# A change to a kernel

A Trainium2 kernel in raw Bass. Each change is traced through the code before it is run; then its result is given, and at the end why.

## The inputs

From the reference program:

~~~python
D_MODEL = 2048
BATCH = 1
SEQ = 256
DEPTH = 1
NUM_MIXERS = 2
N_GLA_LAYERS = (DEPTH + NUM_MIXERS - 1) // NUM_MIXERS
N_GDN_LAYERS = DEPTH // NUM_MIXERS
EPS = 1e-6
CHUNK = 64
PLE_DIM = 256
D_FF = ((8 * D_MODEL + 3 * 256 - 1) // (3 * 256)) * 256
GLA_HEADS = 4
GLA_DK = D_MODEL // (2 * GLA_HEADS)
GLA_DV = D_MODEL // GLA_HEADS
GLA_KEY_DIM = GLA_HEADS * GLA_DK
GLA_VAL_DIM = GLA_HEADS * GLA_DV
GLA_GATE_RANK = 16
GLA_GATE_NORM = 16.0
GLA_PROJ = 2 * GLA_KEY_DIM + 2 * GLA_VAL_DIM + 2 * GLA_GATE_RANK
GDN_QK_HEADS = D_MODEL // 128
GDN_V_HEADS = 2 * GDN_QK_HEADS
GDN_DK = 128
GDN_DV = 128
GDN_KEY_DIM = GDN_QK_HEADS * GDN_DK
GDN_VAL_DIM = GDN_V_HEADS * GDN_DV
GDN_CONV_DIM = 2 * GDN_KEY_DIM + GDN_VAL_DIM
CONV_W = 5
GDN_PROJ = GDN_CONV_DIM + GDN_VAL_DIM + 4 * GDN_V_HEADS
HEAD_DIM = 64
A_HEADS = 8
A_WIDTH = A_HEADS * HEAD_DIM
CHUNK_2 = 128
B_WIDTH = 768
CONV_WIDTH = 3
DILATION_PATTERNS = ((128, 1), (512, 4), (2048, 16))
D_FF_2 = 4 * D_MODEL
def setup_inputs(seed=0):
    out = dict(first_inputs(seed))
    for name, value in second_inputs(seed + 1).items():
        if name != "x":
            out[name + "_2"] = value
    return out
def setup_inputs(seed=0):
    import zlib
    import numpy as np
    out = dict(_drawn_inputs(seed))
    spreads = {}
    factors = {'ple_norm': 5.79,
     'attn_norm_2': 2.733,
     'q_norm_2': 44.828,
     'k_norm_2': 42.734,
     'mlp_norm_2': 11.393,
     'sgu_b_2': 4.743}
    for name, (base, spread) in spreads.items():
        noise = np.random.default_rng([zlib.crc32(name.encode()), seed]).standard_normal(out[name].shape)
        drawn = base * np.exp(spread * noise) if base else spread * noise
        out[name] = __import__('jax').numpy.asarray(drawn.astype(out[name].dtype))
    for name, factor in factors.items():
        out[name] = (out[name] * factor).astype(out[name].dtype)
    return out
~~~

## The kernel

This version passes the check below. Parts that the changes do not touch are left out, as marked.

~~~python
import numpy as np
import concourse.bass as bass
from concourse import mybir
from contextlib import ExitStack
F32 = mybir.dt.float32
F32R = mybir.dt.float32r
U32 = mybir.dt.uint32
ALU = mybir.AluOpType
ACT = mybir.ActivationFunctionType
AX = mybir.AxisListType
P = 128
T = 256
D = 2048
DT = D // P
EPS = 1e-6
RING = 8
KP = DT // 2
GLA_H = 4
GLA_U = 8
DV_T = 4
LEVELS = [1, 2, 4, 8, 16, 32, 64, 128]
FFN_HALVES = [24, 20]
MLP_HALF = 32
HD = 64
C_H = 12
N_IN2 = 44
Q0, K0, V0, AV0, AU0, BC0, BX0, BB0 = 0, 6, 12, 18, 22, 26, 32, 38
NEG = -1.0e38
OUT2_ORDER = [0, 1, 2, 3, 10, 11, 12, 13, 4, 5, 6, 7, 14, 15, 8, 9]
GAINS = ["mixer", "ffn", "ple", "final", "attn2", "mlp2"]
class Stage:
    def __init__(self, name, k, groups, u, slot0, group0):
        self.name, self.k, self.groups, self.u = name, k, groups, u
        self.kp = k // 2
        self.slot0, self.group0 = slot0, group0
        self.iters = groups // u
        self.body_slots = u * self.kp
# ... lines 38 to 44 left out
    stages, slot, group = {}, RING, 0
    for name, k, groups, u in order:
# ... lines 47 to 51 left out
STAGES, N_SLOTS = plan()
def build(nc, A, out):
    st = STAGES
    with ExitStack() as ctx:
        def sb(name, shape, dt=F32, where=ctx):
            return where.enter_context(nc.sbuf_tensor(name, shape, dt))
        def sem(name):
            return ctx.enter_context(nc.semaphore(name))
# ... lines 60 to 64 left out
            xs = sb("xs", [P, DT, 2, T], F32R, where=place)
# ... lines 66 to 74 left out
        ones = sb("ones", [P, P])
# ... lines 76 to 78 left out
        half = sb("half", [P, 2, T])
        total = sb("total", [P, 2, T])
        scaled = sb("scaled", [P, 2, T])
# ... lines 82 to 92 left out
        root_tables = sb("root_tables", [P, 16])
        with ExitStack() as gla:
            cum = sb("cum", [P, 2, GLA_U, T], where=gla)
            dec = sb("dec", [P, 2, GLA_U, T], where=gla)
            qk_dec = sb("qk_dec", [P, 2, GLA_U, T], where=gla)
            qk = sb("qk", [P, 2, GLA_U, T], where=gla)
# ... lines 99 to 127 left out
        ps = ctx.enter_context(nc.psum_tensor("ps", [P, 8, 512], F32))
# ... lines 129 to 131 left out
        slots_used = sem("slots_used")
        half_ready = sem("half_ready")
# ... lines 134 to 136 left out
        tile_ready = sem("tile_ready")
        silu_done = sem("silu_done")
        prod_done = sem("prod_done")
        h_done = sem("h_done")
        sq_ready = sem("sq_ready")
        sq_added = sem("sq_added")
        norm_sum = sem("norm_sum")
        norm_ms = sem("norm_ms")
        norm_root = sem("norm_root")
        norm_done = sem("norm_done")
        sq_step = sem("sq_step")
        x_loaded = [sem(f"x_loaded{c}") for c in range(4)]
        gains_loaded = sem("gains_loaded")
        ones_loaded = sem("ones_loaded")
        x_again = sem("x_again")
        consts = sem("consts")
        late_consts = sem("late_consts")
        out_stored = sem("out_stored")
        act_step = sem("act_step")
        dve_step = sem("dve_step")
        x_sq = sem("x_sq")
        lr_done = sem("lr_done")
        lr_half = sem("lr_half")
        lr_ready = sem("lr_ready")
        gk_done = sem("gk_done")
        gk_read = sem("gk_read")
        ls_step = sem("ls_step")
        ls_ready = sem("ls_ready")
        vt_done = sem("vt_done")
        vt_read = sem("vt_read")
        s_done = sem("s_done")
        s_read = sem("s_read")
        cum_ready = sem("cum_ready")
        q_arg = sem("q_arg")
        k_arg = sem("k_arg")
        dec_exp = sem("dec_exp")
        dec_ready = sem("dec_ready")
        o_done = sem("o_done")
        o_read = sem("o_read")
        rh_ready = sem("rh_ready")
# ... lines 177 to 213 left out
        N_CONST = 9
        block = ctx.enter_context(nc.Block())
        def wait(eng, s, n):
            if not isinstance(n, int) or n > 0:
                eng.wait_ge(s, n)
        def first_time(it):
            return isinstance(it, int) and it == 0
        def iterate(eng, n, body):
            body(0)
            if n > 1:
                with eng.Fori(1, n) as it:
                    body(it)
        tiles_before = {"qk": 16}
# ... lines 227 to 237 left out
        def _(sp):
            def turn(t):
                for c in range(RING // 2):
                    wait(sp, lo_ready, RING * (t - 1) + 2 * c + 2)
                    sp.dma_start(raw[:, 2 * c:2 * c + 2], A["stream"][RING // 2 * t + c]).then_inc(raw_loaded[c], 16)
            sp.dma_start(ones[:], A["ones"]).then_inc(ones_loaded, 16)
            turn(0)
            for dst, src in ((ident, "ident"), (w_up, "w_up"), (b_gate, "b_gate"), (out_gain, "out_gain"), (masks, "masks"),
# ... lines 246 to 250 left out
            for j in range(DT):
                sp.wait_ge(evict_done, e0 + j + 1)
                sp.dma_start(out[:, j], h[:, j]).then_inc(out_stored, 16)
            sp.wait_ge(out_stored, 16 * DT)
        def through_in2(eng, body):
            body(0)
            with eng.Fori(1, 3) as it:
                body(it)
            for it in range(3, st["in2"].iters):
                body(it)
        def in2_group(s, it, u):
            return it * s.u + u if s.name == "in2" and isinstance(it, int) else -1
        def y_tile(k):
            return 22 + k if k < 10 else 6 + k
        def causal3():
            return causal[:].rearrange("p (a i) -> p a i", a=1).broadcast_to([P, 8, P])
        @block.tensor
        def _(pe):
            def slot(n, r, kp, moving, banks, first, last):
                pe.wait_ge(lo_ready, n + 1)
                for a in range(2):
                    x = moving(2 * kp + a)
                    for b, bank in enumerate(banks):
                        w = slice(b * P, (b + 1) * P)
                        pe.matmul(ps[:, bank, :], w_hi[:, r, a, w], x.rearrange("p a t -> p (a t)"),
                                  start=first and a == 0, stop=last and a == 1, skip_group_check=True)
                        mm = pe.matmul(ps[:, bank, 0:T], w_lo[:, r, a, w], x[:, 0],
                                       start=False, stop=last and a == 1, skip_group_check=True)
                mm.then_inc(slots_used, 1)
            def groups(s, it, moving, needs=(), norm_of_input=None, after=None):
                for u in range(s.u):
                    wait(pe, sum_done, 2 * (s.group0 + it * s.u + u - 1))
                    for kp in range(s.kp):
                        if first_time(it) and u == 0:
                            for at, s_, count in needs:
                                if at == kp:
                                    pe.wait_ge(s_, count)
                        local = u * s.kp + kp
                        slot(s.slot0 + it * s.body_slots + local, local % RING, kp, moving,
                             [2 * (u % 2), 2 * (u % 2) + 1], kp == 0, kp == s.kp - 1)
                        if first_time(it) and (u, kp) == (0, 5) and norm_of_input is not None:
                            norm_of_input()
                    if after is not None:
                        after(u)
            def stage(name, moving, needs=(), norm_of_input=None):
                iterate(pe, st[name].iters, lambda it: groups(st[name], it, moving, needs, norm_of_input))
            def norm(k, cols):
                def go():
                    pe.wait_ge(sq_added, k)
                    for c in range(cols):
                        mm = pe.matmul(ps[:, 4, c * T:(c + 1) * T], ones[:], sq_sum[:, c], start=True, stop=True,
                                       skip_group_check=True)
                    mm.then_inc(norm_sum, 1)
                return go
            def x_norm(c):
                pe.wait_ge(x_sq, 4 * c + 4)
                for j in range(4 * c, 4 * c + 4):
                    mm = pe.matmul(ps[:, 4, 0:T], ones[:], cum[:, j // 8, j % 8], start=j == 0, stop=j == DT - 1,
                                   skip_group_check=True)
                return mm
            for c in range(4):
                for kp in (2 * c, 2 * c + 1):
                    pe.wait_ge(tile_ready, 2 * kp + 2)
                    slot(kp, kp, kp, lambda k: xs[:, k], [5], kp == 0, kp == KP - 1)
                if c == 0:
                    pe.wait_ge(ones_loaded, 16)
                else:
                    x_norm(c - 1)
            x_norm(3).then_inc(norm_sum, 1)
            groups(st["qk"], 0, lambda k: xs[:, k])
            pe.wait_ge(consts, 16 * N_CONST)
            pe.wait_ge(lr_ready, 1)
            for n in range(8):
                wait(pe, gk_read, n - 3)
                for c in range(2):
                    z, u = (2 * n + c) // GLA_U, (2 * n + c) % GLA_U
                    mm = pe.matmul(ps[:, 4 + n % 4, c * T:(c + 1) * T], w_up[:, z, u], lr_t[0:32], start=True,
                                   stop=True, skip_group_check=True)
                mm.then_inc(gk_done, 1)
            with pe.Fori(1, st["qk"].iters) as it:
                groups(st["qk"], it, lambda k: xs[:, k])
            def scores(lv):
                src, cross = qk if lv == 0 else qk_dec, lv == len(LEVELS)
                if lv:
                    pe.wait_ge(dec_ready, 2 * lv)
                for hp in range(2):
                    pe.wait_ge(s_read, 2 * lv + hp - 1) if lv else pe.wait_ge(gk_read, 8)
                    for hh in range(2):
                        for jt in range(2):
# ... lines 340 to 346 left out
            def turn_v(g):
                pe.wait_ge(evict_done, 2 * (st["v"].group0 + g) + 2)
                pe.wait_ge(vt_read, g) if g else pe.wait_ge(gk_read, 8)
                for tt in range(2):
                    for b in range(2):
                        mm = pe.transpose(ps[:, 7, (2 * tt + b) * P:(2 * tt + b + 1) * P], scaled[:, b, tt * P:(tt + 1) * P],
                                          ident[:])
                mm.then_inc(vt_done, 1)
            for n in range(len(LEVELS)):
                def after(u, n=n):
                    if 1 <= 2 * n + u <= 8:
                        turn_v(2 * n + u - 1)
                    if n == 0 and u == 0:
                        pe.wait_ge(evict_done, 2 * st["v"].group0)
                        scores(0)
                    if u == 1:
                        scores(n + 1)
                groups(st["v" if n < 4 else "og"], n % 4, lambda k: xs[:, k], after=after)
            def ple_groups(first_g, last_g):
                s = st["ple_proj"]
                for g in range(first_g, last_g):
                    pe.wait_ge(sum_done, 2 * (s.group0 + g - 1))
                    slot(s.slot0 + g, g, 0, lambda k: p_split[:, k], [2 * (g % 2), 2 * (g % 2) + 1], True, True)
# ... lines 370 to 373 left out
            for n in range(8):
                wait(pe, o_read, n - 3)
                for c in range(2):
                    dv = 2 * n + c
# ... lines 378 to 383 left out
            pe.wait_ge(o_read, 8)
            pe.wait_ge(o_sq_sum, 3 * GLA_H)
            for hd in range(GLA_H):
                n = hd * DV_T
                for tt in range(2):
                    mm = pe.matmul(ps[:, 6, tt * GLA_H + hd:tt * GLA_H + hd + 1],
                                   cum[:, n // 8, n % 8, tt * P:(tt + 1) * P], ones[:, 0:1], start=True, stop=True,
                                   skip_group_check=True)
            mm.then_inc(norm_sum, 1)
            ple_groups(5, 7)
            pe.wait_ge(rh_ready, 1)
# ... lines 395 to 411 left out
            def head_squares():
                pe.wait_ge(qk_sq, 2)
                for tt in range(2):
                    for j in range(12):
                        mm = pe.matmul(ps[:, 4, tt * 24 + 2 * j:tt * 24 + 2 * j + 2], sq_qk[:, j, tt * P:(tt + 1) * P],
                                       head_pair[:], start=True, stop=True, skip_group_check=True)
                mm.then_inc(hs_done, 1)
            def head_rstd(n):
                wait(pe, qn_ready, 2 * (n - 2))
                for c in range(2):
                    for tt in range(2):
                        r = r_wide[:, tt, 4 * n + 2 * c:4 * n + 2 * c + 2].rearrange("p a b -> p (a b)")
                        mm = pe.matmul(ps[:, 4 + n % 3, c * T + tt * P:c * T + (tt + 1) * P], r, ident[:],
                                       start=True, stop=True, skip_group_check=True)
                mm.then_inc(rb_done, 1)
            def turn_v2(n):
                pe.wait_ge(evict_done, 2 * st["in2"].group0 + V0 + 2 * n + 2)
                wait(pe, v2_read, n)
                for tt in range(2):
                    for b in range(2):
                        mm = pe.transpose(ps[:, 7, (2 * tt + b) * P:(2 * tt + b + 1) * P],
                                          proj[:, V0 + 2 * n + b, tt * P:(tt + 1) * P], ident[:])
                mm.then_inc(v2_done, 1)
            def head_scores(hd):
                pe.wait_ge(qn_ready, 12)
                wait(pe, sc_read, 2 * (hd - 2))
                j, rows = hd // 2, slice(HD * (hd % 2), HD * (hd % 2) + HD)
                for tt in range(2):
                    mm = pe.matmul(ps[:, 4 + hd % 3, tt * T:(tt + 1) * T], proj[rows, Q0 + j, tt * P:(tt + 1) * P],
                                   proj[rows, K0 + j], start=True, stop=True, skip_group_check=True)
                mm.then_inc(sc_done, 1)
            def gating(n):
                pe.wait_ge(wm_ready, 1)
                pe.wait_ge(v2_read, 5)
                wait(pe, ya_sum, n)
                for c in range(2):
                    mm = pe.matmul(ps[:, 7, c * T:(c + 1) * T], v2_nat[:, c, 768 + n * P:768 + (n + 1) * P],
                                   sgu_wt[:, 2 * n:2 * n + 2].rearrange("p a i -> p (a i)"), start=True, stop=True,
                                   skip_group_check=True)
                mm.then_inc(ya_done, 1)
            def turn_weights(hd):
                pe.wait_ge(sc_read, 2 * C_H)
                pe.wait_ge(pw_ready, 2 * (hd + 1))
                wait(pe, pt_read, hd - 1)
                for s_ in range(2):
                    for tt in range(2):
                        mm = pe.transpose(ps[:, 4 + hd % 2, s_ * T + tt * P:s_ * T + (tt + 1) * P],
                                          prob[:, hd, tt, s_ * P:(s_ + 1) * P], ident[:])
                mm.then_inc(pt_done, 1)
            def weighted_v(j):
                pe.wait_ge(pt_read, 2 * j + 2)
                wait(pe, yc_lo, j)
                for g in (2 * j, 2 * j + 1):
                    for s_ in range(2):
                        mm = pe.matmul(ps[HD * (g % 2):HD * (g % 2) + HD, 6, 0:T], v2_nat[:, s_, g * HD:(g + 1) * HD],
                                       prob_t[:, g % 2, s_], start=s_ == 0, stop=s_ == 1, skip_group_check=True)
                mm.then_inc(yc_done, 1)
# ... lines 469 to 502 left out
        def tile_no(s, it, u, b):
            return 2 * (s.group0 + it * s.u + u) + b
        def tile_of(s, it, u, b):
            if hidden.get(s.name) == "swiglu":
                return 2 * (it * (s.u // 2) + u // 2) + b
            return 2 * (it * s.u + u) + b
        def slots_body(s, it, split, finish, before, extra=None):
# ... lines 510 to 523 left out
        def slots_loop(eng, s, split, finish, before, extra=None):
            iterate(eng, s.iters, lambda it: slots_body(s, it, split, finish, before, extra if first_time(it) else None))
        @block.scalar
        def _(act):
            def split(n, r, turn):
                if r % 2 == 0:
                    act.wait_ge(raw_loaded[r // 2], 16 * (turn + 1))
                wait(act, slots_used, n - RING + 1)
                act.activation(w_hi[:, r], raw[:, r], ACT.Copy).then_inc(hi_ready, 1)
            def second(s, it, u, b):
                e, j = tile_no(s, it, u, b), tile_of(s, it, u, b)
                kind = hidden.get(s.name)
                if kind == "swiglu" and u % 2 == 0:
                    act.wait_ge(evict_done, e + 1)
                    act.activation(act_gate[:, b], scaled[:, b], ACT.Silu).then_inc(silu_done, 1)
                elif kind:
                    act.wait_ge(prod_done, prods[s.name] + j + 1)
                    act.wait_ge(consts, 16 * N_CONST)
                    act.activation(acts[:, j, 0], prod[:, b], ACT.Copy).then_inc(x_hi_ready, 1)
                elif s.name in residual:
                    added, gain = residual[s.name]
                    act.wait_ge(evict_done, e + 1)
                    wait(act, sq_added, added + j - 1)
                    act.wait_ge(consts, 16 * N_CONST)
                    act.activation(xs[:, j, 0], h[:, j], ACT.Copy, scale=gains[:, gain, j]).then_inc(x_hi_ready, 1)
                    act.activation(sq[:, b, 0], h[:, j], ACT.Square).then_inc(sq_ready, 1)
                elif in2_group(s, it, u) >= BB0 // 2:
                    act.wait_ge(prod_done, conv_prods + j - BB0 + 1)
                    act.activation(acts[:, y_tile(4 + j - BB0), 0], prod[:, b], ACT.Copy).then_inc(x_hi_ready, 1)
                elif s.name == "ple_gate":
                    act.wait_ge(evict_done, e + 1)
                    act.activation(act_gate[:, b], scaled[:, b], ACT.Sigmoid).then_inc(silu_done, 1)
            def third(s, it, u, b):
                if s.name == "ple_gate":
                    j = tile_of(s, it, u, b)
                    act.wait_ge(h_done, j + 1)
                    wait(act, sq_added, 32 + j - 1)
                    act.wait_ge(consts, 16 * N_CONST)
                    act.activation(acts[:, j, 0], h[:, j], ACT.Copy, scale=gain_fa[:, j]).then_inc(x_hi_ready, 1)
                    act.activation(sq[:, b, 0], h[:, j], ACT.Square)
                    act.activation(sq[:, b, 1], h[:, j], ACT.Square, scale=gains[:, 3, j]).then_inc(sq_ready, 1)
            def halves(s, it, u, b):
                act.wait_ge(slots_used, s.slot0 + (it * s.u + u + 1) * s.kp)
                wait(act, sum_done, tile_no(s, it, u, b) - 1)
                act.activation(half[:, b], ps[:, 2 * (u % 2) + b, T:2 * T], ACT.Copy).then_inc(half_ready, 1)
            def finish(s, it, u, step):
                if step < 2:
                    halves(s, it, u, step)
                if 1 <= step < 3:
                    second(s, it, u, step - 1)
                if step == 3:
                    third(s, it, u, 0)
                    third(s, it, u, 1)
            def square_root(n):
                act.wait_ge(norm_ms, n)
                act.activation(root[:], ms[:], ACT.Sqrt).then_inc(norm_root, 1)
            def norm_root_at(n, u, kp):
                if (u, kp) == (1, 0):
                    act.activation(root_tables[:, n:n + 1], ones[:, 0:1], ACT.Sqrt)
                if (u, kp) == (1, 2):
                    square_root(n)
            def stage(name, before, extra=None):
                slots_loop(act, st[name], split, finish, st[before] if before else None, extra)
            def yc_split(j):
                act.wait_ge(yc_done, j + 1)
                act.activation(acts[:, y_tile(10 + j), 0], ps[:, 6, 0:T], ACT.Copy).then_inc(yc_hi, 1)
            act.dma_start(gains[:], A["gains"]).then_inc(gains_loaded, 16)
            for c in range(4):
                act.dma_start(h[:, 4 * c:4 * c + 4], A["x"][:, 4 * c:4 * c + 4]).then_inc(x_loaded[c], 16)
            act.wait_ge(gains_loaded, 16)
            for c in range(4):
                act.wait_ge(x_loaded[c], 16)
                for j in range(4 * c, 4 * c + 4):
                    act.activation(xs[:, j, 0], h[:, j], ACT.Copy, scale=gains[:, 0, j]).then_inc(x_hi_ready, 1)
                for r in (2 * c, 2 * c + 1):
                    split(r, r, 0)
            def during_qk(it, u, kp):
                if (it, u, kp) == (0, 0, 1):
                    square_root(1)
                if (it, u, kp) == (0, 0, 4):
                    act.wait_ge(slots_used, RING)
                    act.activation(half[:, 0], ps[:, 5, T:2 * T], ACT.Copy).then_inc(lr_half, 1)
                if it == 2 and kp == 2:
                    act.wait_ge(ls_step, u + 1)
                    act.activation(dec[:, u], dec[:, u], ACT.Exp, scale=-1.0).then_inc(act_step, 1)
                if it == 2 and kp == 3:
                    act.wait_ge(act_step, u + 1)
                    act.activation(dec[:, u], dec[:, u], ACT.Ln, bias=1.0).then_inc(ls_ready, 1)
            def during_v_og(n, u, kp):
                if u == 0 and kp in (3, 6):
                    part = 0 if kp == 3 else 1
                    act.wait_ge(k_arg if part else q_arg, n + 1)
                    act.activation(dec[:, part], dec[:, part], ACT.Exp, scale=1.0 / 16).then_inc(dec_exp, 1)
                if (n, u, kp) == (len(LEVELS) - 1, 1, 5):
                    act.wait_ge(dec_ready, 2 * len(LEVELS))
                    act.dma_start(p_raw[:], A["p"]).then_inc(late_consts, 16)
                g = 2 * n + u - 2
                if kp == 7 and 0 <= g < 8:
                    act.wait_ge(vt_done, g + 1)
                    act.activation(v_nat[:, :, 2 * g * P:(2 * g + 2) * P],
                                   ps[:, 7].rearrange("p (a c) -> p a c", a=2), ACT.Copy).then_inc(vt_read, 1)
            for it in range(4):
                slots_body(st["qk"], it, split, finish, None, lambda u, kp: during_qk(it, u, kp))
# ... lines 627 to 630 left out
            for r in range(RING):
                split(s.slot0 + r, r, s.slot0 // RING)
                if r == 0:
                    act.wait_ge(late_consts, 16)
                    act.activation(p_split[:, :, 0], p_raw[:], ACT.Copy).then_inc(p_hi, 1)
                if r >= 4:
                    finish(st["og"], st["og"].iters - 1, 1, r - 4)
            def ple_halves(g):
                act.wait_ge(slots_used, s.slot0 + g + 1)
                act.wait_ge(sum_done, 2 * (s.group0 + g))
                act.activation(half[:], ps[:, 2 * (g % 2):2 * (g % 2) + 2, T:2 * T], ACT.Copy).then_inc(half_ready, 2)
            for g in range(4):
                ple_halves(g)
# ... lines 644 to 652 left out
            ple_halves(4)
            act.wait_ge(og_used, DT)
            act.dma_start(h[:], A["x"]).then_inc(x_again, 16)
            act.wait_ge(norm_ms, 2)
            act.activation(small[:, 2, 0:8], small[:, 1, 0:8], ACT.Sqrt).then_inc(norm_root, 1)
            for g in (5, 6):
                ple_halves(g)
            def y_hi(u, kp):
                if u == 0 and kp < GLA_H:
                    tiles = slice(kp * DV_T, (kp + 1) * DV_T)
                    if kp == 2:
                        act.wait_ge(slots_used, s.slot0 + RING)
                    act.wait_ge(y_ready, kp + 1)
                    act.activation(acts[:, tiles, 0], y[:, tiles], ACT.Copy).then_inc(y_hi_ready, 1)
                if (u, kp) == (0, 0):
                    ple_halves(7)
# ... lines 669 to 730 left out
        def cut(x, size):
            return x.rearrange("p u (n b s) -> p (u n) b s", b=2, s=size)
        def references(f, b, size):
            pairs = GLA_U * T // (2 * size)
            return (f[:, :, 0, size - 1:size].broadcast_to([P, pairs, size]),
                    b[:, :, 1, 0:1].broadcast_to([P, pairs, size]))
# ... lines 737 to 744 left out
                def two(i):
                    for b in range(2):
                        k = done + i * 2 + b
                        pool.wait_ge(sq_ready, k + 1)
                        wait(pool, sq_added, k)
                        pool.tensor_tensor(sq_sum[:, 0:cols], sq_sum[:, 0:cols], sq[:, b, 0:cols], ALU.add)\
                            .then_inc(sq_added, 1)
# ... lines 752 to 783 left out
        def _(dve):
            steps = [0]
            def link(ins):
                steps[0] += 1
                ins.then_inc(dve_step, 1)
                dve.wait_ge(dve_step, steps[0])
            def split(n, r, turn):
                dve.wait_ge(hi_ready, n + 1)
                dve.tensor_tensor(w_lo[:, r], raw[:, r], w_hi[:, r].bitcast(F32), ALU.subtract).then_inc(lo_ready, 1)
            def add_halves(s, it, u, b):
                e = tile_no(s, it, u, b)
                dve.wait_ge(half_ready, e + 1)
                wait(dve, evict_done, e - 1)
                dve.tensor_tensor(total[:, b], ps[:, 2 * (u % 2) + b, 0:T], half[:, b], ALU.add).then_inc(sum_done, 1)
                dve.wait_ge(sum_done, e + 1)
                return e
            targets = {"qk": qk, "v": None, "og": h}
            def first(s, it, u, b):
# ... lines 802 to 818 left out
                elif hidden.get(name) == "swiglu" and u % 2 == 0:
                    dve.tensor_tensor(scaled[:, b], total[:, b], rs[:], ALU.mult).then_inc(evict_done, 1)
                elif hidden.get(name) == "swiglu":
                    dve.tensor_tensor(gate[:, b], total[:, b], rs[:], ALU.mult).then_inc(evict_done, 1)
                    dve.wait_ge(evict_done, e + 1)
                    dve.wait_ge(silu_done, prods[name] + j + 1)
                    wait(dve, tile_ready, tiles_in(name) + j - 1)
                    dve.tensor_tensor(prod[:, b], gate[:, b], act_gate[:, b], ALU.mult).then_inc(prod_done, 1)
                elif hidden.get(name) == "relu2":
                    dve.tensor_tensor(scaled[:, b], total[:, b], rs[:], ALU.mult).then_inc(evict_done, 1)
                    dve.wait_ge(evict_done, e + 1)
                    wait(dve, tile_ready, tiles_in(name) + j - 1)
                    dve.scalar_tensor_tensor(out=prod[:, b], in0=scaled[:, b], scalar=0.0, in1=scaled[:, b],
                                             op0=ALU.max, op1=ALU.mult).then_inc(prod_done, 1)
                elif name == "ple_gate":
                    dve.tensor_tensor(scaled[:, b], total[:, b], rs[:], ALU.mult).then_inc(evict_done, 1)
                elif name == "out2":
                    dve.scalar_tensor_tensor(out=scaled[:, b], in0=h[:, j], scalar=gains[:, 3, j],
                                             in1=rs_final[:], op0=ALU.mult, op1=ALU.mult).then_inc(h_done, 1)
                    dve.wait_ge(h_done, 16 + j + 1)
                    dve.tensor_tensor(h[:, j], scaled[:, b], total[:, b], ALU.add).then_inc(evict_done, 1)
                else:
                    dve.tensor_tensor(h[:, j], h[:, j], total[:, b], ALU.add).then_inc(evict_done, 1)
            def tiles_in(name):
                return tiles_before[name]
            def then(s, it, u, b):
# ... lines 845 to 848 left out
                if kind:
                    dve.wait_ge(x_hi_ready, tiles_in(s.name) + j + 1)
                    dve.tensor_tensor(acts[:, j, 1], prod[:, b], acts[:, j, 0].bitcast(F32), ALU.subtract)\
                        .then_inc(tile_ready, 1)
                elif s.name in residual:
                    dve.wait_ge(x_hi_ready, tiles_in(s.name) + j + 1)
                    dve.scalar_tensor_tensor(out=xs[:, j, 1], in0=h[:, j], scalar=gains[:, residual[s.name][1], j],
                                             in1=xs[:, j, 0].bitcast(F32), op0=ALU.mult, op1=ALU.subtract)\
                        .then_inc(tile_ready, 1)
                elif in2_group(s, it, u) >= BB0 // 2:
                    dve.wait_ge(x_hi_ready, tiles_in("in2") + j - BB0 + 1)
                    y = y_tile(4 + j - BB0)
                    dve.tensor_tensor(acts[:, y, 1], prod[:, b], acts[:, y, 0].bitcast(F32), ALU.subtract)\
                        .then_inc(tile_ready, 1)
                elif s.name == "ple_gate":
                    dve.wait_ge(silu_done, 44 + j + 1)
                    dve.tensor_tensor(prod[:, b], act_gate[:, b], ple_val[:, j], ALU.mult).then_inc(prod_done, 1)
                    dve.wait_ge(prod_done, 44 + j + 1)
                    dve.tensor_tensor(h[:, j], h[:, j], prod[:, b], ALU.add).then_inc(h_done, 1)
            def last(s, it, u, b):
                if s.name == "ple_gate":
                    j = tile_of(s, it, u, b)
                    dve.wait_ge(x_hi_ready, tiles_in(s.name) + j + 1)
                    dve.scalar_tensor_tensor(out=acts[:, j, 1], in0=h[:, j], scalar=gain_fa[:, j],
                                             in1=acts[:, j, 0].bitcast(F32), op0=ALU.mult, op1=ALU.subtract)\
                        .then_inc(tile_ready, 1)
            def finish(s, it, u, step):
                if step < 2:
                    first(s, it, u, step)
                else:
                    then(s, it, u, step - 2)
                if step == 3:
                    last(s, it, u, 0)
                    last(s, it, u, 1)
            def stage(name, before, extra=None):
                slots_loop(dve, st[name], split, finish, st[before] if before else None, extra)
            def newton(out_, r, x, tmp):
                link(dve.reciprocal(out_, r))
                link(dve.tensor_tensor(tmp, out_, out_, ALU.mult))
                link(dve.scalar_tensor_tensor(out=tmp, in0=tmp, scalar=-0.5, in1=x, op0=ALU.mult, op1=ALU.mult))
                link(dve.scalar_tensor_tensor(out=out_, in0=tmp, scalar=1.5, in1=out_, op0=ALU.add, op1=ALU.mult))
            def norm_begin(k):
                dve.wait_ge(norm_sum, k)
                dve.tensor_scalar(ms[:], ps[:, 4, 0:T], 1.0 / D, EPS, ALU.mult, ALU.add).then_inc(norm_ms, 1)
            def norm_end(k, dst):
                dve.wait_ge(norm_root, k)
                newton(dst, root[:], ms[:], newt[:])
            def norm_hook(k, sums=None):
                def go(u, kp):
                    if (u, kp) == (1, 1):
                        norm_begin(sums or k)
                    if (u, kp) == (1, 3):
                        norm_end(k, rs[:])
                return go
            dve.wait_ge(gains_loaded, 16)
            link(dve.tensor_tensor(gain_fa[:], gains[:, 3], gains[:, 4], ALU.mult))
            for c in range(4):
                for j in range(4 * c, 4 * c + 4):
                    dve.wait_ge(x_hi_ready, j + 1)
                    dve.scalar_tensor_tensor(out=xs[:, j, 1], in0=h[:, j], scalar=gains[:, 0, j],
                                             in1=xs[:, j, 0].bitcast(F32), op0=ALU.mult, op1=ALU.subtract)\
                        .then_inc(tile_ready, 1)
                for r in (2 * c, 2 * c + 1):
                    split(r, r, 0)
            cumf = cum[:].rearrange("p a b t -> p (a b) t")
            bgf = b_gate[:].rearrange("p a b -> p (a b)")
            def during_qk(it, u, kp):
                if (it, u, kp) == (0, 0, 0):
                    norm_begin(1)
                if (it, u, kp) == (0, 0, 2):
                    norm_end(1, rs[:])
                if (it, u, kp) == (1, 0, 0):
                    dve.wait_ge(consts, 16 * N_CONST)
                if (it, u, kp) == (0, 0, 4):
                    dve.wait_ge(lr_half, 1)
                    link(dve.tensor_tensor(total[:, 0], ps[:, 5, 0:T], half[:, 0], ALU.add))
                    dve.tensor_tensor(lr_t[:], total[:, 0], rs[:], ALU.mult).then_inc(lr_ready, 1)
                    dve.wait_ge(lr_ready, 1)
                if it == 1 and kp < 4:
                    n = 4 * u + kp
                    dve.wait_ge(gk_done, n + 1)
                    for c in range(2):
                        ins = dve.tensor_scalar(cumf[:, 2 * n + c], ps[:, 4 + n % 4, c * T:(c + 1) * T],
                                                bgf[:, 2 * n + c:2 * n + c + 1], None, ALU.add)
                    ins.then_inc(gk_read, 1)
                if it == 2 and kp == 1:
                    dve.wait_ge(gk_read, 8)
                    dve.scalar_tensor_tensor(out=dec[:, u], in0=cum[:, u], scalar=-1.0, in1=cum[:, u], op0=ALU.mult,
                                             op1=ALU.max).then_inc(ls_step, 1)
                if it == 3 and kp == 0:
                    dve.wait_ge(ls_ready, u + 1)
                    link(dve.scalar_tensor_tensor(out=dec[:, u], in0=cum[:, u], scalar=0.0, in1=dec[:, u], op0=ALU.min,
                                                  op1=ALU.subtract))
                    if u == 0:
                        link(dve.memset(qk_dec[:, 0, 0], 1.0))
                    else:
                        link(dve.memset(cum[:, 1, :, 0:1], 0.0))
                if it == 3 and kp in (1, 2, 3, 7):
                    for c in range(2 * (min(kp, 4) - 1), 2 * min(kp, 4)):
                        if u == 0:
                            ins = dve.tensor_tensor_scan(cum[:, 0, c], qk_dec[:, 0, 0], dec[:, 0, c], 0.0, ALU.mult, ALU.add)
                        else:
                            ins = dve.tensor_tensor_scan(cum[:, 1, c, 1:T], qk_dec[:, 0, 0, 1:T], dec[:, 1, c, 0:T - 1],
                                                         0.0, ALU.mult, ALU.add)
                    if (u, kp) == (1, 7):
                        ins.then_inc(cum_ready, 1)
                        dve.wait_ge(cum_ready, 1)
                    else:
                        link(ins)
            def scores_out(lv):
                for hp in range(2):
                    dve.wait_ge(s_done, 2 * lv + hp + 1)
                    wait(dve, s_read, 2 * lv + hp)
                    for hh in range(2):
                        hd = 2 * hp + hh
# ... lines 964 to 972 left out
            def during_v_og(n, u, kp):
# ... lines 974 to 976 left out
                if (u, kp) == (0, 0):
                    wait(dve, dec_ready, 2 * n)
                    dve.tensor_tensor(dq[:, :, 1], f[:, :, 1], ref_f, ALU.subtract)
                if (u, kp) == (0, 1):
# ... lines 981 to 983 left out
                if u == 1 and kp in (0, 2):
# ... lines 985 to 987 left out
                    dve.wait_ge(dec_exp, 2 * n + part + 1)
                    dve.tensor_tensor(qk_dec[:, part], qk[:, part], dec[:, part], ALU.mult).then_inc(dec_ready, 1)
                if (u, kp) == (1, 3) and n == 0:
                    scores_out(0)
# ... lines 992 to 1006 left out
            def ple_add(g):
                dve.wait_ge(half_ready, 2 * (s.group0 + g + 1))
                dve.tensor_tensor(ple_val[:, 2 * g:2 * g + 2], ps[:, 2 * (g % 2):2 * (g % 2) + 2, 0:T], half[:], ALU.add)\
                    .then_inc(sum_done, 2)
# ... lines 1011 to 1019 left out
            ple_add(4)
            dve.wait_ge(norm_sum, 2)
            dve.tensor_scalar(small[:, 1, 0:8], ps[:, 6, 0:8], 1.0 / 512, EPS, ALU.mult, ALU.add).then_inc(norm_ms, 1)
            dve.wait_ge(norm_root, 2)
            newton(small[:, 0, 0:8], small[:, 2, 0:8], small[:, 1, 0:8], small[:, 3, 0:8])
            rh = small[:, 0, 0:8].rearrange("p (a b) -> p a b", b=1)
            dve.tensor_copy(rh_wide[:], rh.broadcast_to([P, 8, P])).then_inc(rh_ready, 1)
            def y_scaled(hd):
                tiles = slice(hd * DV_T, (hd + 1) * DV_T)
                r = ps[:, 4 + hd // 2, (hd % 2) * T:(hd % 2 + 1) * T].rearrange("p (a t) -> p a t", a=1)
                dve.tensor_tensor(o[:, tiles], o[:, tiles], r.broadcast_to([P, DV_T, T]), ALU.mult).then_inc(y_ready, 1)
            for g in (5, 6):
                ple_add(g)
            dve.wait_ge(og_used, DT)
            dve.wait_ge(rh_done, 1)
            y_scaled(0)
            def y_lo(u, kp):
                if u == 0 and kp < GLA_H:
                    tiles = slice(kp * DV_T, (kp + 1) * DV_T)
                    if kp + 1 < GLA_H:
                        y_scaled(kp + 1)
                    if kp % 2 == 0:
                        dve.wait_ge(y_hi_ready, kp + 1)
                        dve.tensor_tensor(acts[:, tiles, 1], o[:, tiles], acts[:, tiles, 0].bitcast(F32), ALU.subtract)\
                            .then_inc(y_lo_even, 1)
                if (u, kp) == (0, 0):
                    ple_add(7)
                    dve.wait_ge(sum_done, 2 * st["gla_out"].group0)
                    dve.memset(small[:, 5, 0:1], 0.0).then_inc(evict_done, DT)
                if (u, kp) == (1, 3):
                    dve.wait_ge(x_again, 16)
            stage("gla_out", None, y_lo)
            stage("ffn_in0", "gla_out", norm_hook(3))
            stage("ffn_out0", "ffn_in0")
            stage("ffn_in1", "ffn_out0")
            stage("ffn_out1", "ffn_in1")
            stage("ple_gate", "ffn_out1", norm_hook(4))
            def two_norms(w, kp):
                if (w, kp) == (1, 1):
                    dve.wait_ge(norm_sum, 5)
                    link(dve.tensor_scalar(rs_final[:], ps[:, 4, 0:T], 1.0 / D, EPS, ALU.mult, ALU.add))
                    link(dve.tensor_scalar(ms[:], rs_final[:], EPS, None, ALU.mult))
                    dve.scalar_tensor_tensor(out=ms[:], in0=ps[:, 4, T:2 * T], scalar=1.0 / D, in1=ms[:], op0=ALU.mult,
                                             op1=ALU.add).then_inc(norm_ms, 1)
                if (w, kp) == (1, 3):
                    norm_end(5, rs[:])
# ... lines 1066 to 1069 left out
            def score_out(hd):
                dve.wait_ge(sc_done, hd + 1)
                for tt in range(2):
                    i = 2 * hd + tt
                    dve.tensor_tensor_reduce(prob[:, hd, tt], ps[:, 4 + hd % 3, tt * T:(tt + 1) * T],
                                             amask[:, hd // 4, tt], 1.0, 2 * NEG, ALU.add, ALU.max,
                                             small[:, 0, i:i + 1]).then_inc(sc_read, 1)
                    dve.wait_ge(sc_read, i + 1)
                    dve.tensor_scalar(small[:, 1, i:i + 1], small[:, 0, i:i + 1], -1.0, None, ALU.mult).then_inc(nm_ready, 1)
            def qk_scaled(n):
                dve.wait_ge(rb_done, n + 1)
                for j in (2 * n, 2 * n + 1):
                    dve.scalar_tensor_tensor(out=proj[:, Q0 + j], in0=proj[:, Q0 + j], scalar=qk_gain[:, j // 6:j // 6 + 1],
                                             in1=ps[:, 4 + n % 3, (j % 2) * T:(j % 2 + 1) * T], op0=ALU.mult,
                                             op1=ALU.mult).then_inc(qn_ready, 1)
# ... lines 1085 to 1088 left out
            def pattern_logits():
                dve.wait_ge(ln_ready, 1)
                link(dve.tensor_tensor(lse, lse, mx, ALU.add))
                link(dve.tensor_tensor(s5[:, 0:8], g3[:, 0], g3[:, 1], ALU.max))
                link(dve.tensor_tensor(s5[:, 0:8], s5[:, 0:8], g3[:, 2], ALU.max))
                for g in range(3):
                    ins = dve.tensor_tensor(w3[:, g], g3[:, g], s5[:, 0:8], ALU.subtract)
                ins.then_inc(lm_ready, 1)
            def pattern_shares():
                dve.wait_ge(wexp, 1)
                link(dve.tensor_tensor(s5[:, 8:16], w3[:, 0], w3[:, 1], ALU.add))
                link(dve.tensor_tensor(s5[:, 8:16], s5[:, 8:16], w3[:, 2], ALU.add))
                for g in range(3):
                    ins = dve.tensor_tensor(d3[:, g], d3[:, g], s5[:, 8:16], ALU.mult)
                link(ins)
                link(dve.reciprocal(den, den))
                link(dve.tensor_tensor(wt, wt, den, ALU.mult))
            def weights(first_i, last_i):
                for i in range(first_i, last_i):
                    dve.tensor_scalar(prob[:, i // 2, i % 2], prob[:, i // 2, i % 2], wt[:, i:i + 1], None, ALU.mult)\
                        .then_inc(pw_ready, 1)
            def gated(n):
                dve.wait_ge(ya_done, n + 1)
                for hf in range(2):
                    rows = slice(HD * hf, HD * hf + HD)
                    src = ps[rows, 7].rearrange("p (c a i) -> p c a i", c=2, a=2)[:, :, hf]
                    ins = dve.tensor_tensor(proj[rows, AV0 + n].rearrange("p (c i) -> p c i", c=2), src,
                                            bias_a[rows, n:n + 1].broadcast_to([HD, 2, P]), ALU.add)
                ins.then_inc(ya_sum, 1)
                dve.wait_ge(ya_sum, n + 1)
                dve.tensor_tensor(proj[:, AU0 + n], proj[:, AU0 + n], proj[:, AV0 + n], ALU.mult).then_inc(ya_ready, 1)
            def convolution(m, step):
                for j in (2 * m, 2 * m + 1):
                    z, c = proj[:, BX0 + j], proj[:, BC0 + j]
                    if step == 0:
                        ins = dve.tensor_tensor(z, z, c, ALU.mult)
                    elif step == 1:
                        ins = dve.tensor_scalar(c, z, conv_w[:, j, 2:3], None, ALU.mult)
                    else:
                        lag = step - 1
                        ins = dve.scalar_tensor_tensor(out=c[:, lag:T], in0=z[:, 0:T - lag], scalar=conv_w[:, j, 2 - lag:3 - lag],
                                                       in1=c[:, lag:T], op0=ALU.mult, op1=ALU.add)
                ins.then_inc(conv_step, 1)
            def yc_lo_part(j):
                dve.wait_ge(yc_hi, j + 1)
                y = y_tile(10 + j)
                dve.tensor_tensor(acts[:, y, 1], ps[:, 6, 0:T], acts[:, y, 0].bitcast(F32), ALU.subtract).then_inc(yc_lo, 1)
# ... lines 1136 to 1183 left out
            def last_yc(u, kp):
                if (u, kp) == (0, 0):
                    yc_lo_part(4)
                if (u, kp) == (0, 7):
                    yc_lo_part(5)
# ... lines 1189 to 1198 left out
def _slots(w):
    k, n = w.shape
    return w.reshape(k // 256, 2, P, n // T, T).transpose(3, 0, 2, 1, 4).reshape(-1, P, 2, T)
def _features(x):
    return x.T.reshape(-1, P, x.shape[0]).transpose(1, 0, 2)
def _per_feature(v):
    return v.reshape(-1, P).T
def lay_out(inputs):
# ... lines 1207 to 1245 left out
    arrays = {
# ... lines 1247 to 1256 left out
        "qk_gain": np.stack([np.tile(g["q_norm_2"][0], 2), np.tile(g["k_norm_2"][0], 2)], 1),
# ... lines 1258 to 1263 left out
def kernel(**inputs):
    import concourse.bacc as bacc
    from concourse.bass_utils import run_bass_kernel_spmd
    arrays = lay_out(inputs)
    nc = bacc.Bacc("TRN2", target_bir_lowering=False, num_devices=1)
    aps = {k: nc.dram_tensor(f"in_{k}", v.shape, mybir.dt.from_np(v.dtype), kind="ExternalInput").ap()
           for k, v in arrays.items()}
    out = nc.dram_tensor("out_t", (P, DT, T), F32, kind="ExternalOutput").ap()
    build(nc, aps, out)
    r = run_bass_kernel_spmd(nc, [{f"in_{k}": v for k, v in arrays.items()}], core_ids=[0])
    return r.results[0]["out_t"].transpose(2, 1, 0).reshape(1, T, D)
~~~

## The check

Each version is built for the chip and then run in the instruction-level simulator with its race detector on. The run must end, and the outputs must be finite and agree with the reference within bounds. A version can fail by a data race, a semaphore race, a deadlock, NaN or inf, wrong values, a read of memory that it has not written, or a refusal by the build. The simulator fills memory that was never written with NaN and refuses most reads of bytes that still belong to an earlier tile.

## Change 1, to the kernel above

~~~diff
--- before.py
+++ after.py
@@ -155,6 +155,8 @@
         act_step = sem("act_step")
         dve_step = sem("dve_step")
         x_sq = sem("x_sq")
+        x_sq_sum = sem("x_sq_sum")
+        place_set = sem("place_set")
         lr_done = sem("lr_done")
         lr_half = sem("lr_half")
         lr_ready = sem("lr_ready")
@@ -302,22 +304,15 @@
                                        skip_group_check=True)
                     mm.then_inc(norm_sum, 1)
                 return go
-            def x_norm(c):
-                pe.wait_ge(x_sq, 4 * c + 4)
-                for j in range(4 * c, 4 * c + 4):
-                    mm = pe.matmul(ps[:, 4, 0:T], ones[:], cum[:, j // 8, j % 8], start=j == 0, stop=j == DT - 1,
-                                   skip_group_check=True)
-                return mm
-            for c in range(4):
-                for kp in (2 * c, 2 * c + 1):
-                    pe.wait_ge(tile_ready, 2 * kp + 2)
-                    slot(kp, kp, kp, lambda k: xs[:, k], [5], kp == 0, kp == KP - 1)
-                if c == 0:
-                    pe.wait_ge(ones_loaded, 16)
-                else:
-                    x_norm(c - 1)
-            x_norm(3).then_inc(norm_sum, 1)
-            groups(st["qk"], 0, lambda k: xs[:, k])
+            for kp in range(KP):
+                pe.wait_ge(tile_ready, 2 * kp + 2)
+                slot(kp, kp, kp, lambda k: xs[:, k], [5], kp == 0, kp == KP - 1)
+            def x_norm():
+                pe.wait_ge(ones_loaded, 16)
+                pe.wait_ge(x_sq_sum, 4)
+                pe.matmul(ps[:, 4, 0:T], ones[:], cum[:, 0, 0], start=True, stop=True, skip_group_check=True)\
+                    .then_inc(norm_sum, 1)
+            groups(st["qk"], 0, lambda k: xs[:, k], norm_of_input=x_norm)
             pe.wait_ge(consts, 16 * N_CONST)
             pe.wait_ge(lr_ready, 1)
             for n in range(8):
@@ -590,6 +585,8 @@
             act.dma_start(gains[:], A["gains"]).then_inc(gains_loaded, 16)
             for c in range(4):
                 act.dma_start(h[:, 4 * c:4 * c + 4], A["x"][:, 4 * c:4 * c + 4]).then_inc(x_loaded[c], 16)
+            act.wait_ge(place_set, 1)
+            act.activation(root_tables[:, 1:2], root_tables[:, 0:1], ACT.Copy)
             act.wait_ge(gains_loaded, 16)
             for c in range(4):
                 act.wait_ge(x_loaded[c], 16)
@@ -598,9 +595,10 @@
                 for r in (2 * c, 2 * c + 1):
                     split(r, r, 0)
             def during_qk(it, u, kp):
-                if (it, u, kp) == (0, 0, 1):
+                if (it, u, kp) == (0, 1, 0):
+                    act.activation(root_tables[:, 2:3], root_tables[:, 0:1], ACT.Sqrt)
+                if (it, u, kp) == (0, 1, 2):
                     square_root(1)
-                if (it, u, kp) == (0, 0, 4):
                     act.wait_ge(slots_used, RING)
                     act.activation(half[:, 0], ps[:, 5, T:2 * T], ACT.Copy).then_inc(lr_half, 1)
                 if it == 2 and kp == 2:
@@ -900,6 +898,7 @@
                     if (u, kp) == (1, 3):
                         norm_end(k, rs[:])
                 return go
+            dve.memset(root_tables[:, 0:1], 1.0).then_inc(place_set, 1)
             dve.wait_ge(gains_loaded, 16)
             link(dve.tensor_tensor(gain_fa[:], gains[:, 3], gains[:, 4], ALU.mult))
             for c in range(4):
@@ -913,13 +912,18 @@
             cumf = cum[:].rearrange("p a b t -> p (a b) t")
             bgf = b_gate[:].rearrange("p a b -> p (a b)")
             def during_qk(it, u, kp):
-                if (it, u, kp) == (0, 0, 0):
+                if (it, u) == (0, 0) and kp < 4:
+                    dve.wait_ge(x_sq, DT)
+                    wait(dve, x_sq_sum, kp)
+                    rest = DT >> (kp + 1)
+                    dve.tensor_tensor(cumf[:, 0:rest], cumf[:, 0:rest], cumf[:, rest:2 * rest], ALU.add).then_inc(x_sq_sum, 1)
+                if (it, u, kp) == (0, 1, 1):
                     norm_begin(1)
-                if (it, u, kp) == (0, 0, 2):
+                if (it, u, kp) == (0, 1, 3):
                     norm_end(1, rs[:])
                 if (it, u, kp) == (1, 0, 0):
                     dve.wait_ge(consts, 16 * N_CONST)
-                if (it, u, kp) == (0, 0, 4):
+                if (it, u, kp) == (0, 1, 3):
                     dve.wait_ge(lr_half, 1)
                     link(dve.tensor_tensor(total[:, 0], ps[:, 5, 0:T], half[:, 0], ALU.add))
                     dve.tensor_tensor(lr_t[:], total[:, 0], rs[:], ALU.mult).then_inc(lr_ready, 1)
@@ -1036,12 +1040,12 @@
             def y_lo(u, kp):
                 if u == 0 and kp < GLA_H:
                     tiles = slice(kp * DV_T, (kp + 1) * DV_T)
-                    if kp + 1 < GLA_H:
-                        y_scaled(kp + 1)
                     if kp % 2 == 0:
                         dve.wait_ge(y_hi_ready, kp + 1)
                         dve.tensor_tensor(acts[:, tiles, 1], o[:, tiles], acts[:, tiles, 0].bitcast(F32), ALU.subtract)\
                             .then_inc(y_lo_even, 1)
+                    if kp + 1 < GLA_H:
+                        y_scaled(kp + 1)
                 if (u, kp) == (0, 0):
                     ple_add(7)
                     dve.wait_ge(sum_done, 2 * st["gla_out"].group0)
~~~

### Trace

1. The hunks, in order.
 - Two semaphores are added, `x_sq_sum` and `place_set`.
 - PE: `x_norm(c)`, 16 accumulating matmuls into bank 4, gives way to one matmul of `cum[:, 0, 0]`, run through `norm_of_input`. The eight low-rank slots into bank 5 stay.
 - ACT: a wait on `place_set` and a Copy from `root_tables` column 0 to column 1.
 - ACT `during_qk`: a Sqrt into column 2 at (0,1,0). `square_root(1)` moves from (0,0,1) to (0,1,2), and the copy of bank 5 into `half[:, 0]` moves from (0,0,4) to (0,1,2).
 - DVE: a memset of `root_tables[:, 0:1]`.
 - DVE `during_qk`: a four-step tree over `cumf` at (0,0,0..3). `norm_begin(1)` moves to (0,1,1), and `norm_end(1)` and the low-rank sum move to (0,1,3).
 - DVE `y_lo`: `y_scaled(kp + 1)` now follows the even subtraction.

2. Tree sum. `rest = DT >> (kp + 1)` gives 8, 4, 2, 1. Tiles 0..7 take 8..15, then 0..3 take 4..7, 0..1 take 2..3, and 0 takes 1. Tile 0 ends as the sum of 16 squares. Is each step ordered with the one before? `wait(dve, x_sq_sum, kp)` needs 1, 2, 3 before the later steps; the Trainium skill's page "VectorE: DVE Perf Modes" says that the DRAIN does not make a read-after-write safe even on one engine. The input is guarded by `dve.wait_ge(x_sq, DT)`, the same total of 16 that the old `4 * c + 4` reached at c = 3. Output and first input coincide exactly, and the second input is disjoint. Closed.

3. PE matmul. `norm_of_input()` is called at `(u, kp) == (0, 5)`, after slot 13 is issued. It waits for `x_sq_sum` 4, which comes from DVE at kp = 3. DVE needs neither slot 13's completion nor `norm_sum` before that. `start=True` on bank 4 with 256 columns is self-contained. The `gk` matmuls reuse banks 4 and 5 only after `lr_ready` 1, which follows DVE's reads of `ms` and bank 5. The next write of `cumf` follows `gk_done`, behind the norm matmul in PE order. Closed.

4. Root tables. `place_set` 1 orders ACT's read of column 0 after the memset. Columns 1 and 2 are distinct from column 0, and ACT writes both. The later Sqrt read of `root_tables[:, 0:1]` is covered by the same wait. No unwritten read appears here.

5. Progress of the moved norm. DVE at (0,1,1) waits for `norm_sum` 1; PE supplies it after slot 13. ACT at (0,1,2) waits for `norm_ms` 1, supplied by DVE at (0,1,1). DVE at (0,1,3) waits for `norm_root` 1 and `lr_half` 1, supplied by ACT at (0,1,2). ACT also waits for `slots_used` 8, reached when the low-rank slots finish. No wait points forward to its own engine. No deadlock here.

6. `half[:, 0]`. Besides the low-rank copy, `halves` writes it: `act.activation(half[:, b], ps[:, 2 * (u % 2) + b, T:2 * T], ACT.Copy)`. The qk stage starts at slot RING = 8 and group 0, since `plan` begins with `slot, group = {}, RING, 0` in effect and qk is the first stage run. Does anything keep ACT's first `halves` write away from DVE's low-rank read?
 The body of `slots_body` is left out. The printed epilogue, `if r >= 4: finish(st["og"], ..., 1, r - 4)`, shows a finished group's steps placed at positions 4..7 of the next eight slots. On that placement group 0's `halves` for b = 0 falls at (0,1,4).

7. The waits before that write, with numbers.
 - `act.wait_ge(slots_used, s.slot0 + (it * s.u + u + 1) * s.kp)` is 8 + 8 = 16.
 - `wait(act, sum_done, tile_no(s, it, u, b) - 1)` is -1, so `wait` emits nothing.
 - The splits of slots 19 and 20 wait for `slots_used` 12 and 13.
 PE reaches 16 from `lo_ready` 16, meaning DVE's split of slot 15, in (0,0,7). PE's own wait before group 1 is `sum_done` 0, also absent.

8. Before the change DVE read the low-rank half at (0,0,4), around slot 12, and `link` made it wait for that read to complete. It then issued the split of slot 15, whose `lo_ready` led to `slots_used` 16. So ACT's wait for 16 implied the read was over.
 Now DVE does the read at (0,1,3), around slot 19: `link(dve.tensor_tensor(total[:, 0], ps[:, 5, 0:T], half[:, 0], ALU.add))`. `slots_used` 16 implies only slot 15. `lr_ready` is waited on by PE and DVE, not by ACT. `norm_root` and `lr_half` run from ACT to DVE and order nothing backwards.

9. Does timing or another edge close it? After `lr_half`, ACT has the splits of slots 19 and 20 and then the overwrite. DVE must first run `norm_end(1)`, four dependent operations each with a `link`, before it reads. Nothing makes ACT wait for those. The Trainium skill's architecture page says engines run in parallel and meet only through semaphores. ACT's overwrite may thus land before or during the read.
 If the hidden body placed `finish` before (0,1,2) instead, the low-rank copy would itself overwrite group 0's half with no `sum_done` wait. That placement does not supply an order through `sum_done` either.

10. Bank 5: ACT reads it before `lr_half`, DVE after. `halves` of group 0 reads bank 0, while DVE reads bank 5. No bank conflict comes from this pair, so the fault lies in the SBUF buffer alone. `total[:, 0]` is rewritten by DVE only, after the linked low-rank sum and the wait on `lr_ready`.

11. `y_lo`. At kp = 0 DVE waits for `y_hi_ready` 1, and ACT needs `y_ready` 1, given by the earlier `y_scaled(0)`. At kp = 0 and 1 `y_scaled(1)` and `y_scaled(2)` follow. At kp = 2 ACT needs `y_ready` 3, already issued at kp = 1, and `y_scaled(3)` follows the subtraction. Tiles of different `hd` do not overlap. No cycle appears.

12. Weighing. The arithmetic of the tree, the new table accesses and the reordering of `y_lo` hold. The moved low-rank read has lost the `slots_used` 16 path that ordered it before ACT's first `halves` write of `half[:, 0]`. A race detector should see a read on DVE and a write on ACT to the same bytes with no edge between them. If the values were compared instead, the low-rank gate could also come out wrong, but the unordered pair is met first. The forecast is a data race on `half[:, 0]` in the first qk iteration, with the hidden `slots_body` as the remaining uncertainty.

Verdict before the run: it fails with a data race (chance of passing: 7 in 100).

### Result

The version failed with a data race.

~~~text
RaceCondition: Single-core race (core 0)
WRITE(half) without proper synchronization with prior op WRITE(half) which is Activation instruction #44, but this WRITE is only synchronized with Activation instructions through #41.
Prior Instruction I-8937 : ACT Activation wait:S[slots_used]>=8 out=[dt.float32@half_set:[[512, 128], [1, 256]]] in=[dt.float32@ps_set+2816:[[4096, 128], [1, 256]], 0, 1, 0] func=ActivationFunctionType.Copy  update:S[lr_half]++1
Current Instruction I-8944 : ACT Activation wait:S[slots_used]>=16 out=[dt.float32@half_set:[[512, 128], [1, 256]]] in=[dt.float32@ps_set+256:[[4096, 128], [1, 256]], 0, 1, 0] func=ActivationFunctionType.Copy  update:S[half_ready]++1
~~~

## Trying a fix

Steps 6 to 9 already found this. Instruction #44, I-8937, is the low-rank copy into half[:, 0] that raises lr_half; I-8944 is the first halves write of those bytes, waiting only for slots_used 16. ACT is known complete only through #41. ACT must wait for lr_ready 1, covering both that copy and DVE's read.

~~~diff
--- before.py
+++ after.py
@@ -561,4 +561,6 @@
                 act.wait_ge(slots_used, s.slot0 + (it * s.u + u + 1) * s.kp)
                 wait(act, sum_done, tile_no(s, it, u, b) - 1)
+                if s.name == "qk" and first_time(it) and (u, b) == (0, 0):
+                    act.wait_ge(lr_ready, 1)
                 act.activation(half[:, b], ps[:, 2 * (u % 2) + b, T:2 * T], ACT.Copy).then_inc(half_ready, 1)
             def finish(s, it, u, step):
~~~

DVE waits for lr_half, links the low-rank sum and only then raises lr_ready, so the new wait orders the copy and the read before the overwrite. DVE needs ACT's work only through (0,1,3), while halves likely starts at (0,1,4), so no cycle is expected. half[:, 1] has no earlier user. The count of lr_ready stays one. The remaining risk is a hidden fault around root_tables or the reordered y_lo in left-out lines. Chance of passing: 86 in 100.

The patched version passed the check.

The run confirms that the wait removes the reported race and that the build and simulated run end with right values; the patched version was not run on a chip. The patch cures the fault for the check and also orders the read on DVE before the overwrite. "ACT must wait for lr_ready 1" is too strong: separate bytes would also do. Placing `halves` at (0,1,4) guessed at left-out lines. ACT gives up running the first `halves` copy beside DVE's low-rank sum.

## Why change 1 failed

The race detector wants an ACT write ordered after the completion of the prior write to the same bytes, even when both come from ACT. The message applies this rule to I-8937 and I-8944. Before the change the order ran through DVE: the wait for `lr_half` at (0,0,4) came before the splits that raise `lo_ready` to 16, and PE needed that count before giving `slots_used` 16. One chain thus covered the copy and DVE's read.

On a chip. This kernel was not run on a chip.

The trace in hindsight. Steps 7 and 8 decided it and hold. Step 12 is false in "should see a read on DVE and a write on ACT": the message names two ACT writes. The trace never tested the copy against the overwrite as a pair, so the fix's "Steps 6 to 9 already found this" is too strong: they found the lost path to `slots_used` 16, but paired the overwrite with DVE's read. The read/write pair it chose is likewise unordered in the printed lines, but no run shows it reported. Steps 6 and 9 rested on the left-out `slots_body` for the placement of `finish`; the message settles that the copy precedes the `halves` write. The patched version keeps the additions of steps 2 to 5 and the reordering of step 11, and passes with them.

To carry over, for the check. When a use of a shared staging buffer is moved later, recompute which semaphore count the next writer waits for and whether that count still follows the moved write as well as its read. Test write against write on one engine such as ACT too, since this race detector wants that pair synchronized.
